# A change to a kernel

A Trainium2 kernel in Tile. Each change is traced through the code before it is run; then its result is given, and at the end why.

## The inputs

From the reference program:

~~~python
D_MODEL = 1024
BATCH = 1
SEQ = 2048
DEPTH = 1
ATTN_HEADS = 4
ATTN_HEAD_DIM = 64
ATTN_V_DIM = 2 * ATTN_HEAD_DIM
ATTN_WIDTH = ATTN_HEADS * ATTN_V_DIM
QK_COLS = ATTN_HEADS * 2 * ATTN_HEAD_DIM
Q_BLOCK = 128
CONV_CHANNELS = D_MODEL // 2
CONV_WIDTH = 31
N_BRANCHES = 2
IN_COLS = 2 * QK_COLS + ATTN_WIDTH + 2 * CONV_CHANNELS + N_BRANCHES * D_MODEL
N_GROUPS = 4
EXPERTS_PER_GROUP = 8
N_EXPERTS = N_GROUPS * EXPERTS_PER_GROUP
EXPERT_FF = D_MODEL // 2
TOP_K = 2
MOE_BLOCK = 128
PLE_DIM = 256
EPS = 1e-6
kernel_name = "hybrid_diffattn_conformer_hmoe_block"
~~~

The reference program's inputs, by name, type and shape:

~~~text
x: float32 [1, 2048, 1024]
p: float32 [1, 1, 2048, 256]
norm_mix: float32 [1, 1024]
w_in: float32 [1, 1024, 4608]
b_conv_in: float32 [1, 1024]
b_gate: float32 [1, 2048]
q_norm: float32 [1, 2, 64]
k_norm: float32 [1, 2, 64]
lambda_q1: float32 [1, 64]
lambda_k1: float32 [1, 64]
lambda_q2: float32 [1, 64]
lambda_k2: float32 [1, 64]
subln: float32 [1, 128]
w_attn_out: float32 [1, 512, 1024]
conv_w: float32 [1, 31, 512]
conv_b: float32 [1, 512]
conv_ln_g: float32 [1, 512]
conv_ln_b: float32 [1, 512]
w_conv_out: float32 [1, 512, 1024]
b_conv_out: float32 [1, 1024]
w_o: float32 [1, 1024, 1024]
norm_ffn: float32 [1, 1024]
w_router_group: float32 [1, 1024, 4]
b_router_group: float32 [1, 4]
w_router_expert: float32 [1, 1024, 32]
b_router_expert: float32 [1, 32]
w1: float32 [1, 32, 1024, 512]
w3: float32 [1, 32, 1024, 512]
w2: float32 [1, 32, 512, 1024]
norm_ple: float32 [1, 1024]
w_ple_gate: float32 [1, 1024, 1024]
b_ple_gate: float32 [1, 1024]
w_ple_proj: float32 [1, 256, 1024]
~~~

## The kernel

This version passes the check below. Parts that the changes do not touch are left out, as marked.

~~~python
import math
from contextlib import ExitStack
import numpy as np
import concourse.bass as bass
import concourse.tile as tile
from concourse import mybir
F32 = mybir.dt.float32
F32R = mybir.dt.float32r
BF16 = mybir.dt.bfloat16
I32 = mybir.dt.int32
AF = mybir.ActivationFunctionType
ALU = mybir.AluOpType
AX = mybir.AxisListType
PSUM = bass.MemoryType.PSUM
DRAM = bass.MemoryType.DRAM
P = 128
S = 2048
D = 1024
NT = S // P
NK = D // P
H = 4
HD = 64
C = 512
CW = 31
EPS = 1e-6
LAM_INIT = 0.8 - 0.6 * math.exp(0.0)
NE = 32
NG = 4
EPG = 8
FF = 512
HALF = 1024
HT = HALF // P
NSTAT = 2 * NE
NBLK = NSTAT + 48
PADS = 64
PV = {}
# ... lines 37 to 43 left out
NPV = _o
def f32(ap):
    return ap.bitcast(F32)
class K:
    def __init__(self, tc, A, out, stop=None):
        self.tc, self.nc, self.A, self.out = tc, tc.nc, A, out
        self.stop = stop
    def split(self, hi, lo, x, lo_eng=None):
        nc = self.nc
        nc.scalar.activation(hi, x, AF.Copy)
        (lo_eng or nc.vector).tensor_tensor(lo, x, f32(hi), ALU.subtract)
    def mm3(self, ps, lh, ll, rh, rl, start, stop):
        nc = self.nc
        nc.tensor.matmul(ps, lh, rh, start=start, stop=False)
        nc.tensor.matmul(ps, lh, rl, start=False, stop=False)
        nc.tensor.matmul(ps, ll, rh, start=False, stop=stop)
    def pv(self, name, j=0, n=1):
        a = PV[name][0] + j
        return self.pvt[:, a : a + n]
    def build(self):
        tc, nc = self.tc, self.nc
        with ExitStack() as ctx:
            cp = ctx.enter_context(tc.tile_pool(name="const", bufs=1))
            self.dr = ctx.enter_context(tc.tile_pool(name="scratch", bufs=1, space=DRAM))
            self.consts(cp)
            dr = self.dr
            self.QH = dr.tile([H, P, S], F32R, name="QH")
            self.QL = dr.tile([H, P, S], F32R, name="QL")
            self.KH = dr.tile([H, P, S], F32R, name="KH")
            self.KL = dr.tile([H, P, S], F32R, name="KL")
            self.V = dr.tile([H, P, NT, 2, P], F32R, name="V")
            self.G = dr.tile([16, P, S], F32, name="G")
            self.AT = dr.tile([4, P, S], F32, name="AT")
            self.HD = dr.tile([S, D], F32, name="HD")
            self.T = dr.tile([S + PADS, D], F32, name="T")
            self.Y = dr.tile([2 * (S + PADS), D], F32, name="Y")
            self.ctx = ctx
            self.CT = dr.tile([4, P, S], F32, name="CT")
            for st in ("mix", "keep", "attn", "merge", "route", "moe", "ple"):
                getattr(self, st)()
                if self.stop == st:
                    break
    def keep(self):
        cp = self.ctx.enter_context(self.tc.tile_pool(name="keep", bufs=1))
        self.L = cp.tile([P, NT, NG + NE], F32, name="L")
        self.wt = cp.tile([P, NT, 2], F32, name="wt")
        self.dst = cp.tile([P, NBLK], I32, name="dst")
        self.idx = cp.tile([P, NBLK], I32, name="idx")
        self.cnt = cp.tile([1, NE], I32, name="cnt")
        self.eid = cp.tile([1, NE], I32, name="eid")
        self.nov = cp.tile([1, NE], I32, name="nov")
        self.ovb = cp.tile([1, NE], I32, name="ovb")
    def consts(self, cp):
        nc, A = self.nc, self.A
        self.pvt = cp.tile([P, NPV], F32, name="pvt")
        nc.sync.dma_start(self.pvt, A["pv"])
        self.bc = cp.tile([P, 36 + 4 * HD], F32, name="bc")
        nc.sync.dma_start(self.bc, A["bc"])
        self.tokm = cp.tile([P, 2 * NT + 1], F32, name="tokm")
        nc.sync.dma_start(self.tokm, A["tokm"])
        cst = cp.tile([P, 4, P], F32, name="cst")
        nc.sync.dma_start(cst, A["cst"])
        self.ident = cst[:, 0, :]
        self.maskb = cp.tile([P, P], BF16, name="maskb")
        nc.vector.tensor_copy(self.maskb, cst[:, 1, :])
        self.identb = cp.tile([P, P], BF16, name="identb")
        nc.vector.tensor_copy(self.identb, cst[:, 0, :])
        self.trib = cp.tile([P, P], BF16, name="trib")
        nc.vector.tensor_copy(self.trib, cst[:, 2, :])
        self.iota = cst[:, 3, :]
        self.onesb = cp.tile([P, P], BF16, name="onesb")
        nc.vector.memset(self.onesb, 1.0)
        self.ones1 = cp.tile([P, 1], F32, name="ones1")
        nc.vector.memset(self.ones1, 1.0)
        self.eps = cp.tile([P, 1], F32, name="eps")
        nc.vector.memset(self.eps, EPS)
        self.qg8 = cp.tile([P, 1], F32, name="qg8")
        nc.vector.tensor_scalar_mul(self.qg8, self.pv("qg"), 1.0 / math.sqrt(HD))
        self.zero = cp.tile([P, P], F32, name="zero")
        nc.vector.memset(self.zero, 0.0)
    def rstd(self, pool, ss, shape, n, tag, bufs=None):
        nc = self.nc
        std = pool.tile(shape, F32, name=tag + "_std", tag=tag + "_std", bufs=bufs)
        nc.scalar.activation(std, ss, AF.Sqrt, bias=self.eps, scale=1.0 / n)
        nc.vector.reciprocal(std, std)
        return std
    def mix(self):
        tc, nc, A = self.tc, self.nc, self.A
        with ExitStack() as ctx:
            up = ctx.enter_context(tc.tile_pool(name="u", bufs=1))
            wp = ctx.enter_context(tc.tile_pool(name="w", bufs=4))
            sp = ctx.enter_context(tc.tile_pool(name="sp", bufs=2))
            cvp = ctx.enter_context(tc.tile_pool(name="cv", bufs=1))
            pp = ctx.enter_context(tc.tile_pool(name="pp", bufs=4, space=PSUM))
            px = ctx.enter_context(tc.tile_pool(name="px", bufs=4, space=PSUM))
            self.up, self.sp, self.pp, self.px, self.cvp = up, sp, pp, px, cvp
            self.avg512 = cvp.tile([P, P], F32, name="avg512")
            nc.vector.memset(self.avg512, 1.0 / C)
            self.halo = cvp.tile([P, 4, CW - 1], F32, name="halo")
            def weights(src, cols):
                hs, ls = [], []
                for q in range(2):
                    raw = wp.tile([P, 4, 384], F32, name="wraw", tag="wraw", bufs=2)[:, :, :cols]
                    nc.sync.dma_start(raw, src[q])
                    wh = wp.tile([P, 4, 384], F32R, name="wh", tag="wh")[:, :, :cols]
                    wl = wp.tile([P, 4, 384], F32R, name="wl", tag="wl")[:, :, :cols]
                    self.split(wh, wl, raw)
                    hs += [wh[:, i, :] for i in range(4)]
                    ls += [wl[:, i, :] for i in range(4)]
                return hs, ls
# ... lines 154 to 157 left out
            def fetch(st):
                kind, _, j = st
                if kind == "head":
                    return weights(A["wqkv"][j], 384)
                return weights(A["wcg"][j + (4 if kind == "gate" else 0)], 256)
            u, stats, w, self.taps = None, None, None, []
            for i, st in enumerate(steps):
                kind, hf, j = st
                t0 = hf * HALF
                if kind == "conv" and j == 0:
                    u = self.mix_u(t0)
                    co = cvp.tile([P, 4, HALF], F32, name="co", tag="co")
# ... lines 170 to 177 left out
    def pump(self, n):
        for f in self.taps[:n]:
            f()
        self.taps = self.taps[n:]
    def mix_u(self, t0):
        nc, A, sp, px = self.nc, self.A, self.sp, self.px
        uh = [self.up.tile([P, HALF], F32R, name=f"uh{k}", tag=f"uh{k}") for k in range(NK)]
        ul = [self.up.tile([P, HALF], F32R, name=f"ul{k}", tag=f"ul{k}") for k in range(NK)]
        for n in range(2):
            ss = sp.tile([P, 4], F32, name="ss", tag="ss")
            a = t0 + n * 512
            for t in range(4):
                xt = sp.tile([P, D], F32, name="xt", tag="xt")
# ... lines 191 to 193 left out
            R = px.tile([P, 512], F32, name="R", tag="px")
# ... lines 195 to 199 left out
            for k in range(NK):
                xT = sp.tile([P, 512], F32, name="xT", tag="xT")
# ... lines 202 to 205 left out
    def channel_major(self, w, u, c, n):
        ps = self.pp.tile([P, 512], F32, name="ps", tag="ps")
        cs, ns = slice(c * P, (c + 1) * P), slice(n * 512, (n + 1) * 512)
        for k in range(NK):
            self.mm3(ps, w[0][k][:, cs], w[1][k][:, cs], u[0][k][:, ns], u[1][k][:, ns], k == 0, k == NK - 1)
        return ps
    def mix_conv(self, j, t0, w, u, co):
        nc, sp = self.nc, self.sp
        cb = sp.tile([P, CW - 1 + HALF], F32, name="cb", tag="cb", bufs=3)
# ... lines 215 to 218 left out
        for n in range(2):
            pg = self.channel_major(w, u, 1, n)
            pa = self.channel_major(w, u, 0, n)
            sg = sp.tile([P, 512], F32, name="sg", tag="sg", bufs=3)
# ... lines 223 to 229 left out
        def tap(i):
            wi = self.pvt[:, cw + i : cw + i + 1]
            if i == 0:
                nc.vector.tensor_scalar(acc, cb[:, 0:HALF], wi, self.pv("conv_b", j), ALU.mult, ALU.add)
            else:
                nc.vector.scalar_tensor_tensor(acc, cb[:, i : i + HALF], wi, acc, ALU.mult, ALU.add)
        self.taps += [lambda i=i: tap(i) for i in range(CW)]
        self.pump(8)
    def mix_gate(self, j, t0, w, u):
        nc, sp = self.nc, self.sp
        for c in range(2):
            for n in range(2):
                ps = self.channel_major(w, u, c, n)
                sg = sp.tile([P, 512], F32, name="sg", tag="sg", bufs=3)
                nc.scalar.activation(sg, ps, AF.Sigmoid, bias=self.pv("b_gate", 2 * j + c))
                nc.scalar.dma_start(self.G[2 * j + c, :, t0 + n * 512 : t0 + (n + 1) * 512], sg)
                self.pump(2)
    def mix_head(self, h, t0, w, u):
        nc, sp, px = self.nc, self.sp, self.px
        (wh, wl), (uh, ul) = w, u
        for g in range(2):
            qk = sp.tile([P, 4, 256], F32, name="qk", tag="qk")
            ss = sp.tile([P, 4, 4], F32, name="qkss", tag="qkss")
            vt = sp.tile([P, 4, 2, P], F32R, name="vt", tag="vt")
            for i in range(4):
                ps = self.pp.tile([P, 512], F32, name="ps", tag="ps")[:, :384]
                ts = slice((g * 4 + i) * P, (g * 4 + i + 1) * P)
                for k in range(NK):
                    self.mm3(ps, uh[k][:, ts], ul[k][:, ts], wh[k], wl[k], k == 0, k == NK - 1)
                nc.scalar.copy(qk[:, i, :], ps[:, :256])
                sq = sp.tile([P, 256], F32, name="sq", tag="sq")
# ... lines 261 to 268 left out
            tq = px.tile([P, 512], F32, name="tq", tag="px")
            tk = px.tile([P, 512], F32, name="tk", tag="px")
            for i in range(4):
                qn = sp.tile([P, 256], F32, name="qn", tag="qn")
                nc.gpsimd.tensor_tensor(
                    qn.rearrange("p (s d) -> p s d", d=HD),
                    qk[:, i, :].rearrange("p (s d) -> p s d", d=HD),
# ... lines 276 to 279 left out
                nc.tensor.transpose(tk[:, i * P : (i + 1) * P], qn[:, P:], self.ident)
            cs = slice(t0 + g * 512, t0 + (g + 1) * 512)
            for ps, gain, DH, DL in ((tq, self.qg8, self.QH, self.QL), (tk, self.pv("kg"), self.KH, self.KL)):
                hi = sp.tile([P, 512], F32R, name="qhi", tag="qhi")
                lo = sp.tile([P, 512], F32R, name="qlo", tag="qlo")
                nc.scalar.activation(hi, ps, AF.Copy, scale=gain)
                nc.vector.scalar_tensor_tensor(lo, ps, gain, f32(hi), ALU.mult, ALU.subtract)
                nc.scalar.dma_start(f32(DH[h, :, cs]), f32(hi))
                nc.scalar.dma_start(f32(DL[h, :, cs]), f32(lo))
    def mix_ln(self, co, t0):
        nc, sp, px = self.nc, self.sp, self.px
        for n in range(2):
            s = slice(n * 512, (n + 1) * 512)
            pm = px.tile([P, 512], F32, name="pm", tag="px")
            for j in range(4):
                nc.tensor.matmul(pm, self.avg512, co[:, j, s], start=j == 0, stop=j == 3)
            pvar = px.tile([P, 512], F32, name="pvar", tag="px")
            for j in range(4):
                nc.vector.tensor_tensor(co[:, j, s], co[:, j, s], pm, ALU.subtract)
                sq = sp.tile([P, 512], F32, name="lnsq", tag="sg", bufs=3)
# ... lines 300 to 302 left out
            for j in range(4):
                y = sp.tile([P, 512], F32, name="lny", tag="sg", bufs=3)
# ... lines 305 to 307 left out
    def attn(self):
        tc, nc = self.tc, self.nc
        with ExitStack() as ctx:
            kp = ctx.enter_context(tc.tile_pool(name="kv", bufs=2))
            ap = ctx.enter_context(tc.tile_pool(name="ap", bufs=4))
            sp = ctx.enter_context(tc.tile_pool(name="asp", bufs=2))
            pS = ctx.enter_context(tc.tile_pool(name="pS", bufs=2, space=PSUM))
            pT = ctx.enter_context(tc.tile_pool(name="pT", bufs=2, space=PSUM))
            pO = ctx.enter_context(tc.tile_pool(name="pO", bufs=1, space=PSUM))
            self.ap_, self.asp, self.pS, self.pT, self.pO = ap, sp, pS, pT, pO
            neglam = sp.tile([P, 1], F32, name="neglam", bufs=1)
            pr = sp.tile([P, 2, HD], F32, name="lampr", bufs=1)
            lam2 = sp.tile([P, 2], F32, name="lam2", bufs=1)
# ... lines 321 to 327 left out
            sub8 = sp.tile([P, 1], F32, name="sub8", bufs=1)
            nc.vector.tensor_scalar_mul(sub8, self.pv("subln"), 1.0 - LAM_INIT)
            todo = None
            for h in range(H):
                Kt = kp.tile([P, 2, S], F32R, name="Kt", tag="K")
                Vt = kp.tile([P, NT, 2, P], F32R, name="Vt", tag="V")
                for m in range(2):
                    ms = slice(m * HD, (m + 1) * HD)
                    nc.sync.dma_start(f32(Kt[:HD, m, :]), f32(self.KH[h, ms, :]))
                    nc.sync.dma_start(f32(Kt[HD:, m, :]), f32(self.KL[h, ms, :]))
                nc.sync.dma_start(f32(Vt), f32(self.V[h]))
                O = sp.tile([P, S], F32, name="O", tag="O")
                pst = pO.tile([P, NT], F32, name="pst", tag="st")
                for hf in range(2):
                    Qt = kp.tile([P, 4, HALF], F32R, name="Qt", tag="Q")
                    for m in range(2):
                        for l, src in enumerate((self.QH, self.QL)):
                            v = f32(src[h, m * HD : (m + 1) * HD, hf * HALF : (hf + 1) * HALF])
                            nc.sync.dma_start(f32(Qt[:HD, 2 * m + l, :]), v)
                            nc.sync.dma_start(f32(Qt[HD:, 2 * m + l, :]), v)
                    for g in range(4):
                        probs = self.attn_probs(hf * 4 + g, g * 256, Qt, Kt)
                        if todo:
                            todo()
                        todo = lambda h=h, g=hf * 4 + g, probs=probs, Vt=Vt, O=O, pst=pst: (
                            self.attn_out(g, probs, Vt, O, pst), g == 7 and self.attn_norm(h, O, pst, sub8))
            todo()
    def attn_norm(self, h, O, pst, sub8):
        nc = self.nc
        r = self.rstd(self.asp, pst, [P, NT], P, "sub")
        for g in range(4):
            R = self.pT.tile([P, 512], F32, name="aR", tag="tp")
# ... lines 360 to 367 left out
    def attn_probs(self, g, q0, Qt, Kt):
        nc, sp = self.nc, self.asp
        nch = (2 * g + 4) // 4
        nm = sp.tile([P, 2, 2, 4], F32, name="nm", tag="nm")
        sums = sp.tile([P, 2, 2, 4], F32, name="sums", tag="sums")
        ps_ = []
        for qi in range(2):
            i = 2 * g + qi
            pr = self.ap_.tile([P, 2, S], F32, name="pr", tag="pr")
            ps_.append(pr)
            for c in range(nch):
                w = min(4, i + 1 - 4 * c) * P
                n = max(w, 256)
                sc = self.pS.tile([P, 2, 512], F32, name="sc", tag="sc")
                qs = slice(q0 + qi * P, q0 + (qi + 1) * P)
                for m in range(2):
                    ks = Kt[:, m, c * 512 : c * 512 + n]
                    last = c == nch - 1
                    nc.tensor.matmul(sc[:, m, :n], Qt[:, 2 * m, qs], ks, start=True, stop=False)
                    nc.tensor.matmul(sc[:, m, :n], Qt[:, 2 * m + 1, qs], ks, start=False, stop=not last)
                    if last:
                        nc.tensor.matmul(sc[:, m, w - P : w], self.identb, self.maskb, start=False, stop=True)
# ... lines 390 to 395 left out
        s = sp.tile([P, 2, 2, 4], F32, name="s", tag="s")
        tot = sp.tile([P, 2, 2], F32, name="tot", tag="tot")
        if nch > 1:
            f = sp.tile([P, 2, 2, 4], F32, name="f", tag="f")
# ... lines 400 to 407 left out
            nc.vector.tensor_tensor(sv, fv, tot.unsqueeze(3).to_broadcast([P, 2, 2, nch]), ALU.mult)
        else:
            nc.vector.reciprocal(s[:, :, :, 0], sums[:, :, :, 0])
            nc.vector.tensor_scalar_mul(s[:, :, 1, 0], s[:, :, 1, 0], self.neglam)
        for qi in range(2):
            i = 2 * g + qi
            for c in range(nch):
                cs = slice(c * 512, c * 512 + min(4, i + 1 - 4 * c) * P)
                p0, p1 = ps_[qi][:, 0, cs], ps_[qi][:, 1, cs]
                if c % 2:
                    nc.scalar.activation(p1, p1, AF.Copy, scale=s[:, qi, 1, c : c + 1])
                else:
                    nc.vector.tensor_scalar_mul(p1, p1, s[:, qi, 1, c : c + 1])
                nc.vector.scalar_tensor_tensor(p0, p0, s[:, qi, 0, c : c + 1], p1, ALU.mult, ALU.add)
        return ps_
    def attn_out(self, g, ps_, Vt, O, pst):
        nc, sp = self.nc, self.asp
        po = self.pO.tile([P, 256], F32, name="po", tag="po")
        for b in range(g + 1):
            tp = self.pT.tile([P, 2, 256], F32, name="tp", tag="tp")
            for j in range(2):
                for qi in range(2):
                    kt = 2 * b + j
                    src = ps_[qi][:, 0, kt * P : (kt + 1) * P] if kt <= 2 * g + qi else self.zero
                    nc.tensor.transpose(tp[:, j, qi * P : (qi + 1) * P], src, self.ident)
            ah = sp.tile([P, 2, 256], F32R, name="ah", tag="ah", bufs=3)
            al = sp.tile([P, 2, 256], F32R, name="al", tag="al", bufs=3)
            self.split(ah, al, tp)
            for j in range(2):
                kt = 2 * b + j
                self.mm3(po, Vt[:, kt, 0, :], Vt[:, kt, 1, :], ah[:, j, :], al[:, j, :], kt == 0, kt == 2 * g + 1)
        nc.scalar.copy(O[:, g * 256 : (g + 1) * 256], po)
        sq = sp.tile([P, 256], F32, name="asq", tag="asq")
# ... lines 441 to 443 left out
    def merge(self):
        tc, nc, A = self.tc, self.nc, self.A
        with ExitStack() as ctx:
            wp = ctx.enter_context(tc.tile_pool(name="mw", bufs=3))
            mp = ctx.enter_context(tc.tile_pool(name="mm", bufs=1))
            sp = ctx.enter_context(tc.tile_pool(name="msp", bufs=2))
            pp = ctx.enter_context(tc.tile_pool(name="mpp", bufs=4, space=PSUM))
            px = ctx.enter_context(tc.tile_pool(name="mpx", bufs=2, space=PSUM))
            pr = ctx.enter_context(tc.tile_pool(name="mpr", bufs=1, space=PSUM))
            gffn = mp.tile([P, D], F32, name="gffn")
            nc.sync.dma_start(gffn, A["g_ffn"])
            wr = mp.tile([P, NK, 36], F32, name="wr")
            nc.sync.dma_start(wr, A["wr"])
            for k in range(NK):
                nc.sync.dma_start(self.T[S:, k * P : (k + 1) * P], self.zero[:PADS, :])
            steps = [(q, s) for q in range(4) for s in range(8)]
            def fetch(i):
                q, s = steps[i]
                raw = wp.tile([P, 2048], F32, name="mraw", tag="mraw", bufs=2)
                nc.sync.dma_start(raw, A["wac"][s] if s < 4 else A["wo"][s - 4])
                wh = wp.tile([P, 2048], F32R, name="mwh", tag="mwh")
                wl = wp.tile([P, 2048], F32R, name="mwl", tag="mwl")
                self.split(wh, wl, raw)
                return wh, wl
            def branch(src, q, tag):
                hi = mp.tile([P, 4, 512], F32R, name=tag + "h", tag=tag + "h")
                lo = mp.tile([P, 4, 512], F32R, name=tag + "l", tag=tag + "l")
                for j in range(4):
                    raw = sp.tile([P, 512], F32, name="braw", tag="braw", bufs=3)
                    nc.sync.dma_start(raw, src[j, :, q * 512 : (q + 1) * 512])
                    self.split(hi[:, j, :], lo[:, j, :], raw)
                return hi, lo
            w = fetch(0)
            bq = [branch(self.AT, 0, "ba"), branch(self.CT, 0, "bc")]
            for i, (q, st) in enumerate(steps):
# ... lines 479 to 481 left out
                if st == 0:
                    br = bq
                    mh = mp.tile([P, NK, 512], F32R, name="mh", tag="mh")
                    ml = mp.tile([P, NK, 512], F32R, name="ml", tag="ml")
                    hq = mp.tile([P, 4, D], F32, name="hq", tag="hq", bufs=2)
                    for t in range(4):
                        a = q * 512 + t * P
                        nc.sync.dma_start(hq[:, t, :], A["x"][a : a + P, :])
                if st < 4:
                    wh, wl = (x.rearrange("p (j m k c) -> p j m k c", j=2, m=2, k=4) for x in cur)
                    for jj in range(2):
                        j = st * 2 + jj
                        ga = sp.tile([P, 2, 512], F32, name="ga", tag="ga")
                        for m in range(2):
                            nc.sync.dma_start(ga[:, m, :], self.G[m * 8 + j, :, q * 512 : (q + 1) * 512])
                        y = []
                        for m in range(2):
                            ps = pp.tile([P, 512], F32, name="mps", tag="mps")
                            for k in range(4):
                                self.mm3(
                                    ps, wh[:, jj, m, k, :], wl[:, jj, m, k, :], br[m][0][:, k, :], br[m][1][:, k, :], k == 0, k == 3
                                )
                            y.append(ps)
                        nc.vector.tensor_tensor(ga[:, 0, :], y[0], ga[:, 0, :], ALU.mult)
                        nc.vector.scalar_tensor_tensor(ga[:, 1, :], y[1], self.pv("b_co", j), ga[:, 1, :], ALU.add, ALU.mult)
                        nc.gpsimd.tensor_tensor(ga[:, 0, :], ga[:, 0, :], ga[:, 1, :], ALU.add)
                        self.split(mh[:, j, :], ml[:, j, :], ga[:, 0, :])
                    if st == 3 and q < 3:
                        bq = [branch(self.AT, q + 1, "ba"), branch(self.CT, q + 1, "bc")]
                else:
                    cc = st - 4
                    wh, wl = (x.rearrange("p (k c) -> p k c", k=NK) for x in cur)
                    for t in range(4):
                        ps = pp.tile([P, 512], F32, name="mps", tag="mps")[:, :256]
                        ts = slice(t * P, (t + 1) * P)
                        for k in range(NK):
                            self.mm3(ps, mh[:, k, ts], ml[:, k, ts], wh[:, k, :], wl[:, k, :], k == 0, k == NK - 1)
                        hs = hq[:, t, cc * 256 : (cc + 1) * 256]
                        nc.vector.tensor_tensor(hs, ps, hs, ALU.add)
                if st == 7:
                    self.merge_tail(q, hq, gffn, wr, sp, px, pr)
    def merge_tail(self, q, hq, gffn, wr, sp, px, pr):
        nc = self.nc
        ss = sp.tile([P, 4], F32, name="hss", tag="hss")
        for t in range(4):
            a = q * 512 + t * P
            junk = sp.tile([P, D], F32, name="tt", tag="tt")
# ... lines 529 to 531 left out
        for t in range(4):
            a = q * 512 + t * P
            tt = sp.tile([P, D], F32, name="tt", tag="tt")
            nc.vector.scalar_tensor_tensor(tt, hq[:, t, :], r[:, t : t + 1], gffn, ALU.mult, ALU.mult)
            nc.scalar.dma_start(self.T[a : a + P, :], tt)
            tT = sp.tile([P, NK, P], F32, name="tT", tag="tT")
            for g in range(2):
                ps = px.tile([P, 512], F32, name="tps", tag="tps")
# ... lines 540 to 542 left out
            lp = pr.tile([P, 36], F32, name="lp", tag="lp")
            for k in range(NK):
                nc.tensor.matmul(lp, tT[:, k, :], wr[:, k, :], start=k == 0, stop=k == NK - 1)
            nc.vector.tensor_tensor(self.L[:, q * 4 + t, :], lp, self.bc[:, :36], ALU.add)
    def route(self):
        tc, nc = self.tc, self.nc
        V = nc.vector
        with ExitStack() as ctx:
            rp = ctx.enter_context(tc.tile_pool(name="rt", bufs=1))
            pp = ctx.enter_context(tc.tile_pool(name="rps", bufs=1, space=PSUM))
            n = 0
            def new(*shape, dt=F32):
                nonlocal n
                n += 1
                return rp.tile([P, *shape], dt, name=f"r{n}")
            def bc(ap, shape, axis):
                return ap.unsqueeze(axis).to_broadcast([P, *shape])
            def first(vals, top, k):
                eq, c, o = new(NT, k), new(NT, k), new(NT, k)
                V.tensor_tensor(eq, vals, bc(top, (NT, k), 2), ALU.is_equal)
                io = bc(self.iota[:, :k], (NT, k), 1)
                V.tensor_scalar(c, eq, -64.0, 64.0, ALU.mult, ALU.add)
                V.tensor_tensor(c, c, io, ALU.add)
                i = new(NT)
                V.tensor_reduce(i, c, AX.X, ALU.min)
                V.tensor_tensor(o, io, bc(i, (NT, k), 2), ALU.is_equal)
                return o
            L = self.L
# ... lines 571 to 607 left out
            E = []
# ... lines 609 to 614 left out
            pre = pp.tile([P, NT, NE], F32, name="pre")
            tot = pp.tile([P, NT, NE], F32, name="tot")
# ... lines 617 to 650 left out
            for k in range(2):
                for dst, src in ((pk, pos), (ek, bc(slot, (NT, NE), 1)), (ok, bc(a, (NT, NE), 1))):
                    tmp = new(NT, NE)
                    V.tensor_tensor(tmp, E[k], src, ALU.mult)
                    V.tensor_reduce(dst[:, :, k], tmp, AX.X, ALU.add)
            pi, bi, mi = new(NT, 2, dt=I32), new(NT, 2, dt=I32), new(NT, 2, dt=I32)
# ... lines 657 to 669 left out
            V.tensor_tensor(own[:1], bc(slot, (NE, NE), 1)[:1], bc(self.iota[:, :NE], (NE, NE), 2)[:1], ALU.is_equal)
            for dst, src in ((self.eid, self.iota[:, :NE]), (self.cnt, cnt), (self.nov, nbf), (self.ovb, a)):
                nc.gpsimd.tensor_tensor(pick[:1], own[:1], bc(src, (NE, NE), 1)[:1], ALU.mult)
                red = new(NE)
                V.tensor_reduce(red[:1], pick[:1], AX.X, ALU.add)
                V.tensor_copy(dst, red[:1])
            pi_ = pp.tile([P, NBLK], F32, name="pidx")
            for t in range(NT):
                for k in range(2):
                    oh = rp.tile([P, P], F32, name="oh", tag="oh", bufs=4)
                    V.tensor_scalar(oh, self.iota, mf[:, t, k : k + 1], None, ALU.is_equal)
                    ob = rp.tile([P, NBLK], F32, name="ob", tag="ob", bufs=4)
                    V.tensor_scalar(ob, self.iota[:, :NBLK], blk[:, t, k : k + 1], self.tokm[:, 2 * t + k : 2 * t + k + 1], ALU.is_equal, ALU.mult)
# ... lines 683 to 688 left out
    def moe(self):
        tc, nc, A = self.tc, self.nc, self.A
        ET = mybir.EngineType
        ctx = self.ctx
        self.wp = ctx.enter_context(tc.tile_pool(name="ew", bufs=8))
        self.ep = ctx.enter_context(tc.tile_pool(name="ep", bufs=2))
        self.eu = ctx.enter_context(tc.tile_pool(name="eu", bufs=4, space=PSUM))
        self.et = ctx.enter_context(tc.tile_pool(name="et", bufs=2, space=PSUM))
        self.ed = ctx.enter_context(tc.tile_pool(name="ed", bufs=2, space=PSUM))
        engines = [ET.PE, ET.Activation, ET.DVE, ET.Pool, ET.SP]
        col = lambda t, b: t[:, b : b + 1]
        w = [self.chunk(A["w13"][0, c]) for c in range(4)] + [self.chunk(A["w2"][0, c]) for c in range(2)]
# ... lines 701 to 704 left out
        with tc.manual_schedule(engines={ET.SP}):
            for e in range(NE):
                nw, more = [], e + 1 < NE
                if more:
                    ne = val(self.eid, e + 1, 0, NE - 1, [ET.SP])
                    src = [A["w13"][bass.ds(ne, 1), c] for c in range(4)] + [A["w2"][bass.ds(ne, 1), c] for c in range(2)]
                    nw = [self.chunk(src[c]) for c in range(2)]
                def early():
                    nonlocal xs1, xt1
                    xt1 = self.turned(xs1)
                    if more:
                        xs1 = self.gather(col(self.idx, 2 * e + 3))
                def late():
                    nonlocal xs0, xt
                    if more:
                        xt = self.turned(xs0)
                    if e + 2 < NE:
                        xs0 = self.gather(col(self.idx, 2 * e + 4))
                xt1 = None
                self.block(w, xt, col(self.dst, 2 * e), early, late)
                n = val(self.cnt, e, 0, S)
                with tc.If(n > P):
                    g = self.ep.tile([P, D], F32, name="g", tag="y", bufs=3)
# ... lines 728 to 738 left out
                if more:
                    nw += [self.chunk(s_) for s_ in src[2:]]
                w = nw
    def column(self, t, b, tag):
        c = self.ep.tile([P, 1], I32, name=tag, tag=tag)
        self.nc.gpsimd.tensor_copy(c, t[:, bass.ds(b, 1)])
        return c
    def chunk(self, src, lo_eng=None):
        nc = self.nc
        raw = self.wp.tile([P, 2048], F32, name="eraw", tag="eraw", bufs=2)
        nc.sync.dma_start(raw, src)
        wh = self.wp.tile([P, 2048], F32R, name="ewh", tag="ewh")
        wl = self.wp.tile([P, 2048], F32R, name="ewl", tag="ewl")
        for i in range(2):
            c = slice(i * 1024, (i + 1) * 1024)
            self.split(wh[:, c], wl[:, c], raw[:, c], lo_eng)
        return wh, wl
    def gather(self, idx, xs=None):
        if xs is None:
            xs = self.ep.tile([P, D], F32, name="xs", tag="xs", bufs=3)
        self.nc.gpsimd.indirect_dma_start(
            out=xs, out_offset=None, in_=self.T[:, :], in_offset=bass.IndirectOffsetOnAxis(ap=idx, axis=0)
        )
        return xs
    def turned(self, x, into=None):
        nc = self.nc
        if into is None:
            into = tuple(self.ep.tile([P, NK, P], F32R, name=n, tag=n) for n in ("xh", "xl"))
        xh, xl = into
        for g in range(2):
            ps = self.et.tile([P, 512], F32, name="tps", tag="et")
            for k in range(4):
                c = g * 4 + k
                nc.tensor.transpose(ps[:, k * P : (k + 1) * P], x[:, c * P : (c + 1) * P], self.ident)
            s = slice(g * 4, g * 4 + 4)
            self.split(xh[:, s, :], xl[:, s, :], ps.rearrange("p (k c) -> p k c", k=4))
        return xh, xl
    def block(self, w, xt, dst, early=lambda: None, late=lambda: None, y=None):
        nc, ep = self.nc, self.ep
        xh, xl = xt
        def up(f, m):
            wh, wl = (x.rearrange("p (k c) -> p k c", k=NK) for x in w[2 * f + m])
            ps = self.eu.tile([P, 256], F32, name="ups", tag="eu")
            for k in range(NK):
                self.mm3(ps, xh[:, k, :], xl[:, k, :], wh[:, k, :], wl[:, k, :], k == 0, k == NK - 1)
            return ps
        def gated(u, v):
            hd = ep.tile([P, 256], F32, name="hd", tag="hd")
            nc.scalar.activation(hd, u, AF.Silu)
            nc.vector.tensor_tensor(hd, hd, v, ALU.mult)
            return hd
        def turn(hd):
            ps = self.et.tile([P, 512], F32, name="hps", tag="et")[:, :256]
            for k in range(2):
                nc.tensor.transpose(ps[:, k * P : (k + 1) * P], hd[:, k * P : (k + 1) * P], self.ident)
            hh = ep.tile([P, 256], F32R, name="hh", tag="hh")
            hl = ep.tile([P, 256], F32R, name="hl", tag="hl")
            self.split(hh, hl, ps)
            return hh, hl
        def down(f, n, ht):
            wh, wl = (x.rearrange("p (k c) -> p k c", k=2) for x in w[4 + f])
            for k in range(2):
                ks, ns = slice(k * P, (k + 1) * P), slice(n * 512, (n + 1) * 512)
                self.mm3(yd[n], ht[0][:, ks], ht[1][:, ks], wh[:, k, ns], wl[:, k, ns], f == 0 and k == 0, f == 1 and k == 1)
        h0 = gated(up(0, 0), up(0, 1))
        early()
        u = up(1, 0)
        t0 = turn(h0)
        h1 = gated(u, up(1, 1))
        yd = [self.ed.tile([P, 512], F32, name="yd", tag="ed") for _ in range(2)]
        down(0, 0, t0)
        t1 = turn(h1)
        down(0, 1, t0)
        late()
        down(1, 0, t1)
        down(1, 1, t1)
        if y is None:
            y = ep.tile([P, D], F32, name="y", tag="y", bufs=3)
        nc.scalar.copy(y[:, :512], yd[0])
        nc.scalar.copy(y[:, 512:], yd[1])
        nc.gpsimd.indirect_dma_start(
            out=self.Y[:, :], out_offset=bass.IndirectOffsetOnAxis(ap=dst, axis=0), in_=y, in_offset=None
        )
    def ple(self):
        nc, A, ep = self.nc, self.A, self.ep
        wg = [self.chunk(A["wpg"][c]) for c in range(4)]
        wq, wql = (x.rearrange("p (k c) -> p k c", k=2) for x in self.chunk(A["wpp"]))
        gb = self.wp.tile([P, 2, D], F32, name="gb", tag="eraw", bufs=2)
        nc.sync.dma_start(gb, A["gbple"])
        for t in range(NT):
            a = t * P
            h2 = ep.tile([P, D], F32, name="h2", tag="h2")
            nc.sync.dma_start(h2, self.HD[a : a + P, :])
            for k in range(2):
                ys = ep.tile([P, D], F32, name="ys", tag="xs", bufs=3)
                nc.sync.dma_start(ys, self.Y[:, :].rearrange("(s k) d -> s k d", k=2)[a : a + P, k, :])
                nc.vector.scalar_tensor_tensor(h2, ys, self.wt[:, t, k : k + 1], h2, ALU.mult, ALU.add)
            hn = ep.tile([P, D], F32, name="hn", tag="y", bufs=3)
            ss = ep.tile([P, 1], F32, name="pss", tag="pss")
            nc.scalar.activation(hn, h2, AF.Square, accum_out=ss)
            r = self.rstd(ep, ss, [P, 1], D, "p")
            nc.vector.scalar_tensor_tensor(hn, h2, r, gb[:, 0, :], ALU.mult, ALU.mult)
            xh, xl = self.turned(hn)
            pt = ep.tile([P, 2, P], F32, name="pt", tag="hd")
            nc.sync.dma_start(pt, A["pT"][t])
            ph = ep.tile([P, 2, P], F32R, name="ph", tag="hh")
            pl = ep.tile([P, 2, P], F32R, name="pl", tag="hl")
            self.split(ph, pl, pt)
            pd = []
            for n in range(2):
                ps = self.ed.tile([P, 512], F32, name="pd", tag="ed")
                for k in range(2):
                    ns = slice(n * 512, (n + 1) * 512)
                    self.mm3(ps, ph[:, k, :], pl[:, k, :], wq[:, k, ns], wql[:, k, ns], k == 0, k == 1)
                pd.append(ps)
            sg = ep.tile([P, D], F32, name="psg", tag="y", bufs=3)
            for c in range(4):
                wh, wl = (x.rearrange("p (k c) -> p k c", k=NK) for x in wg[c])
                ps = self.eu.tile([P, 256], F32, name="gps", tag="eu")
                for k in range(NK):
                    self.mm3(ps, xh[:, k, :], xl[:, k, :], wh[:, k, :], wl[:, k, :], k == 0, k == NK - 1)
                cs = slice(c * 256, (c + 1) * 256)
                nc.vector.tensor_tensor(sg[:, cs], ps, gb[:, 1, cs], ALU.add)
                nc.scalar.activation(sg[:, cs], sg[:, cs], AF.Sigmoid)
            for n in range(2):
                ns = slice(n * 512, (n + 1) * 512)
                nc.vector.tensor_tensor(sg[:, ns], sg[:, ns], pd[n], ALU.mult)
            nc.gpsimd.tensor_tensor(sg, sg, h2, ALU.add)
            nc.scalar.dma_start(self.out[a : a + P, :], sg)
def layout(inputs):
    a = {k: np.asarray(v)[0] for k, v in inputs.items()}
    f = np.ascontiguousarray
    x = a["x"]
    w = a["w_in"].reshape(2, 4, P, -1)
    def cols(*parts):
        return np.concatenate([w[..., i : i + n] for i, n in parts], -1).transpose(0, 2, 1, 3)
    def pc(v):
        return v.reshape(-1, P).T
    pv = np.concatenate([
        pc(a["norm_mix"]), pc(a["b_conv_in"]), pc(a["b_gate"]), pc(a["q_norm"].reshape(-1)), pc(a["k_norm"].reshape(-1)),
        pc(a["subln"]), a["conv_w"].reshape(CW, 4, P).transpose(2, 1, 0).reshape(P, -1), pc(a["conv_b"]), pc(a["conv_ln_g"]),
        pc(a["conv_ln_b"]), pc(a["b_conv_out"]), pc(a["norm_ple"]),
    ], 1)
    i = np.arange(P, dtype=np.float32)
    cst = np.stack([
        np.eye(P), np.where(i[None, :] <= i[:, None], 0.0, -1e30), i[:, None] < i[None, :], np.broadcast_to(i, (P, P)),
    ], 1).astype(np.float32)
    def bcast(*vs):
        v = np.concatenate(vs)
        return np.broadcast_to(v, (P, v.size))
    we, wc = a["w_attn_out"].reshape(4, P, 4, 2, P), a["w_conv_out"].reshape(4, P, 4, 2, P)
    w13 = np.stack([a["w1"], a["w3"]], 1).reshape(NE, 2, NK, P, 2, 256)
    out = {
        "tokm": np.concatenate([
            (np.arange(2 * S, dtype=np.float32) - 2 * S).reshape(NT, P, 2).transpose(1, 0, 2).reshape(P, -1), i[:, None],
        ], 1),
        "wac": np.stack([we, wc]).transpose(3, 2, 4, 0, 1, 5).reshape(4, P, 2048),
        "wo": a["w_o"].reshape(NK, P, 4, 256).transpose(2, 1, 0, 3).reshape(4, P, 2048),
        "g_ffn": bcast(a["norm_ffn"]),
        "wr": np.concatenate([a["w_router_group"], a["w_router_expert"]], 1).reshape(NK, P, 36).transpose(1, 0, 2),
        "w13": w13.transpose(0, 4, 1, 3, 2, 5).reshape(NE, 4, P, 2048),
        "w2": a["w2"].reshape(NE, 2, 2, P, D).transpose(0, 1, 3, 2, 4).reshape(NE, 2, P, 2048),
        "wpg": a["w_ple_gate"].reshape(NK, P, 4, 256).transpose(2, 1, 0, 3).reshape(4, P, 2048),
        "wpp": a["w_ple_proj"].reshape(2, P, D).transpose(1, 0, 2).reshape(P, 2048),
        "gbple": np.stack([bcast(a["norm_ple"]), bcast(a["b_ple_gate"])], 1),
        "pT": a["p"][0].reshape(NT, P, 2, P).transpose(0, 3, 2, 1),
        "bc": bcast(a["b_router_group"], a["b_router_expert"], a["lambda_q1"], a["lambda_k1"], a["lambda_q2"], a["lambda_k2"]),
        "x": x, "xT": f(x.T), "pv": f(pv), "cst": f(cst),
        "wqkv": np.stack([cols((h * P, P), (512 + h * P, P), (1024 + h * P, P)) for h in range(H)]),
        "wcg": np.stack([cols((1536 + j * P, P), (2048 + j * P, P)) for j in range(4)]
                        + [cols((2560 + j * 256, 256)) for j in range(8)]),
    }
    return {k: f(v) for k, v in out.items()}
def body(tc, A, out, stop=None):
    k = K(tc, A, out, stop)
    k.build()
    return k
def kernel(**inputs):
    import concourse.bacc as bacc
    from concourse.bass_utils import run_bass_kernel_spmd
    nc = bacc.Bacc("TRN2", target_bir_lowering=False, num_devices=1)
    arrays = {f"in_{k}": v for k, v in layout(inputs).items()}
    A = {k[3:]: nc.dram_tensor(k, v.shape, mybir.dt.from_np(v.dtype), kind="ExternalInput").ap() for k, v in arrays.items()}
    out = nc.dram_tensor("out", (S, D), F32, kind="ExternalOutput").ap()
    with tile.TileContext(nc) as tc:
        body(tc, A, out)
    r = run_bass_kernel_spmd(nc, [arrays], core_ids=[0])
    return r.results[0]["out"].reshape(1, S, D)
~~~

## The check

Each version is built for the chip and then run in the instruction-level simulator with its race detector on. The run must end, and the outputs must be finite and agree with the reference within bounds. A version can fail by a data race, a semaphore race, a deadlock, NaN or inf, wrong values, a read of memory that it has not written, or a refusal by the build. The simulator fills memory that was never written with NaN and refuses most reads of bytes that still belong to an earlier tile. Tile gives a tile its slot at its first write; tiles of one tag take their slots in the order in which the code first writes them, while other ready work may be reordered; a deadlock over slots is found when the kernel is built. The race detector takes semaphore waits and drains, with what follows from them, as order. Queue order serves between TensorE's matmuls and transposes, except in the row-tile case below; on another engine it does not order a compute instruction's write after an earlier compute instruction's read, whatever the distance. It also counts as data races, when nothing orders them, two engines on one PSUM bank and 32-partition quadrant, reads included; two matmuls from different row tiles of one tiling mode into one bank and quadrant; and two Pool instructions in which different Q7 cores both read or both write the same 16 partitions, the cores being counted from each operand's start partition. A wait on an engine's compute instruction covers its earlier compute instructions. Most reads of SBUF or PSUM bytes last written under another tensor's name are refused, padding included.

## Change 1, to the kernel above

~~~diff
--- before.py
+++ after.py
@@ -690,14 +690,14 @@
         tc, nc, A = self.tc, self.nc, self.A
         ET = mybir.EngineType
         ctx = self.ctx
-        self.wp = ctx.enter_context(tc.tile_pool(name="ew", bufs=8))
+        self.wp = ctx.enter_context(tc.tile_pool(name="ew", bufs=16))
         self.ep = ctx.enter_context(tc.tile_pool(name="ep", bufs=2))
         self.eu = ctx.enter_context(tc.tile_pool(name="eu", bufs=4, space=PSUM))
         self.et = ctx.enter_context(tc.tile_pool(name="et", bufs=2, space=PSUM))
         self.ed = ctx.enter_context(tc.tile_pool(name="ed", bufs=2, space=PSUM))
         engines = [ET.PE, ET.Activation, ET.DVE, ET.Pool, ET.SP]
         col = lambda t, b: t[:, b : b + 1]
-        w = [self.chunk(A["w13"][0, c]) for c in range(4)] + [self.chunk(A["w2"][0, c]) for c in range(2)]
+        w = [self.unit(A["we"][0, c]) for c in range(12)]
         xs0, xs1 = self.gather(col(self.idx, 0)), self.gather(col(self.idx, 1))
         xt = self.turned(xs0)
         xs0 = self.gather(col(self.idx, 2))
@@ -707,8 +707,8 @@
                 nw, more = [], e + 1 < NE
                 if more:
                     ne = val(self.eid, e + 1, 0, NE - 1, [ET.SP])
-                    src = [A["w13"][bass.ds(ne, 1), c] for c in range(4)] + [A["w2"][bass.ds(ne, 1), c] for c in range(2)]
-                    nw = [self.chunk(src[c]) for c in range(2)]
+                    src = [A["we"][bass.ds(ne, 1), c] for c in range(12)]
+                    nw = [self.unit(src[c]) for c in range(4)]
                 def early():
                     nonlocal xs1, xt1
                     xt1 = self.turned(xs1)
@@ -737,22 +737,21 @@
                                 self.gather(self.column(self.idx, b, "ix"), g)
                                 self.block(w, self.turned(g, xt1), self.column(self.dst, b, "dx"), y=g)
                 if more:
-                    nw += [self.chunk(s_) for s_ in src[2:]]
+                    nw += [self.unit(src[c], nc.gpsimd if c in self.pool_units else nc.vector) for c in range(4, 12)]
                 w = nw
     def column(self, t, b, tag):
         c = self.ep.tile([P, 1], I32, name=tag, tag=tag)
         self.nc.gpsimd.tensor_copy(c, t[:, bass.ds(b, 1)])
         return c
-    def chunk(self, src, lo_eng=None):
+    def unit(self, src, lo_eng=None):
         nc = self.nc
-        raw = self.wp.tile([P, 2048], F32, name="eraw", tag="eraw", bufs=2)
+        raw = self.wp.tile([P, 1024], F32, name="eraw", tag="eraw", bufs=5)
         nc.sync.dma_start(raw, src)
-        wh = self.wp.tile([P, 2048], F32R, name="ewh", tag="ewh")
-        wl = self.wp.tile([P, 2048], F32R, name="ewl", tag="ewl")
-        for i in range(2):
-            c = slice(i * 1024, (i + 1) * 1024)
-            self.split(wh[:, c], wl[:, c], raw[:, c], lo_eng)
+        wh = self.wp.tile([P, 1024], F32R, name="ewh", tag="ewh")
+        wl = self.wp.tile([P, 1024], F32R, name="ewl", tag="ewl")
+        self.split(wh, wl, raw, lo_eng)
         return wh, wl
+    pool_units = (9, 11)
     def gather(self, idx, xs=None):
         if xs is None:
             xs = self.ep.tile([P, D], F32, name="xs", tag="xs", bufs=3)
@@ -777,10 +776,10 @@
         nc, ep = self.nc, self.ep
         xh, xl = xt
         def up(f, m):
-            wh, wl = (x.rearrange("p (k c) -> p k c", k=NK) for x in w[2 * f + m])
             ps = self.eu.tile([P, 256], F32, name="ups", tag="eu")
             for k in range(NK):
-                self.mm3(ps, xh[:, k, :], xl[:, k, :], wh[:, k, :], wl[:, k, :], k == 0, k == NK - 1)
+                wh, wl = (x[:, k % 4 * 256 : (k % 4 + 1) * 256] for x in w[4 * f + 2 * m + k // 4])
+                self.mm3(ps, xh[:, k, :], xl[:, k, :], wh, wl, k == 0, k == NK - 1)
             return ps
         def gated(u, v):
             hd = ep.tile([P, 256], F32, name="hd", tag="hd")
@@ -796,10 +795,10 @@
             self.split(hh, hl, ps)
             return hh, hl
         def down(f, n, ht):
-            wh, wl = (x.rearrange("p (k c) -> p k c", k=2) for x in w[4 + f])
             for k in range(2):
+                wh, wl = w[8 + 2 * f + k]
                 ks, ns = slice(k * P, (k + 1) * P), slice(n * 512, (n + 1) * 512)
-                self.mm3(yd[n], ht[0][:, ks], ht[1][:, ks], wh[:, k, ns], wl[:, k, ns], f == 0 and k == 0, f == 1 and k == 1)
+                self.mm3(yd[n], ht[0][:, ks], ht[1][:, ks], wh[:, ns], wl[:, ns], f == 0 and k == 0, f == 1 and k == 1)
         h0 = gated(up(0, 0), up(0, 1))
         early()
         u = up(1, 0)
@@ -821,13 +820,14 @@
         )
     def ple(self):
         nc, A, ep = self.nc, self.A, self.ep
-        wg = [self.chunk(A["wpg"][c]) for c in range(4)]
-        wq, wql = (x.rearrange("p (k c) -> p k c", k=2) for x in self.chunk(A["wpp"]))
-        gb = self.wp.tile([P, 2, D], F32, name="gb", tag="eraw", bufs=2)
-        nc.sync.dma_start(gb, A["gbple"])
+        wq = [self.unit(A["wpp"][k]) for k in range(2)]
+        wg = [[self.unit(A["wpg"][c, i]) for i in range(2)] for c in range(4)]
+        gb = [self.wp.tile([P, D], F32, name=f"gb{i}", tag="eraw", bufs=5) for i in range(2)]
+        for i in range(2):
+            nc.sync.dma_start(gb[i], A["gbple"][i])
         for t in range(NT):
             a = t * P
-            h2 = ep.tile([P, D], F32, name="h2", tag="h2")
+            h2 = self.wp.tile([P, D], F32, name="h2", tag="ewl")
             nc.sync.dma_start(h2, self.HD[a : a + P, :])
             for k in range(2):
                 ys = ep.tile([P, D], F32, name="ys", tag="xs", bufs=3)
@@ -837,7 +837,7 @@
             ss = ep.tile([P, 1], F32, name="pss", tag="pss")
             nc.scalar.activation(hn, h2, AF.Square, accum_out=ss)
             r = self.rstd(ep, ss, [P, 1], D, "p")
-            nc.vector.scalar_tensor_tensor(hn, h2, r, gb[:, 0, :], ALU.mult, ALU.mult)
+            nc.vector.scalar_tensor_tensor(hn, h2, r, gb[0], ALU.mult, ALU.mult)
             xh, xl = self.turned(hn)
             pt = ep.tile([P, 2, P], F32, name="pt", tag="hd")
             nc.sync.dma_start(pt, A["pT"][t])
@@ -849,16 +849,16 @@
                 ps = self.ed.tile([P, 512], F32, name="pd", tag="ed")
                 for k in range(2):
                     ns = slice(n * 512, (n + 1) * 512)
-                    self.mm3(ps, ph[:, k, :], pl[:, k, :], wq[:, k, ns], wql[:, k, ns], k == 0, k == 1)
+                    self.mm3(ps, ph[:, k, :], pl[:, k, :], wq[k][0][:, ns], wq[k][1][:, ns], k == 0, k == 1)
                 pd.append(ps)
             sg = ep.tile([P, D], F32, name="psg", tag="y", bufs=3)
             for c in range(4):
-                wh, wl = (x.rearrange("p (k c) -> p k c", k=NK) for x in wg[c])
                 ps = self.eu.tile([P, 256], F32, name="gps", tag="eu")
                 for k in range(NK):
-                    self.mm3(ps, xh[:, k, :], xl[:, k, :], wh[:, k, :], wl[:, k, :], k == 0, k == NK - 1)
+                    wh, wl = (x[:, k % 4 * 256 : (k % 4 + 1) * 256] for x in wg[c][k // 4])
+                    self.mm3(ps, xh[:, k, :], xl[:, k, :], wh, wl, k == 0, k == NK - 1)
                 cs = slice(c * 256, (c + 1) * 256)
-                nc.vector.tensor_tensor(sg[:, cs], ps, gb[:, 1, cs], ALU.add)
+                nc.vector.tensor_tensor(sg[:, cs], ps, gb[1][:, cs], ALU.add)
                 nc.scalar.activation(sg[:, cs], sg[:, cs], AF.Sigmoid)
             for n in range(2):
                 ns = slice(n * 512, (n + 1) * 512)
@@ -887,7 +887,7 @@
         v = np.concatenate(vs)
         return np.broadcast_to(v, (P, v.size))
     we, wc = a["w_attn_out"].reshape(4, P, 4, 2, P), a["w_conv_out"].reshape(4, P, 4, 2, P)
-    w13 = np.stack([a["w1"], a["w3"]], 1).reshape(NE, 2, NK, P, 2, 256)
+    w13 = np.stack([a["w1"], a["w3"]], 1).reshape(NE, 2, 2, 4, P, 2, 256)
     out = {
         "tokm": np.concatenate([
             (np.arange(2 * S, dtype=np.float32) - 2 * S).reshape(NT, P, 2).transpose(1, 0, 2).reshape(P, -1), i[:, None],
@@ -896,11 +896,12 @@
         "wo": a["w_o"].reshape(NK, P, 4, 256).transpose(2, 1, 0, 3).reshape(4, P, 2048),
         "g_ffn": bcast(a["norm_ffn"]),
         "wr": np.concatenate([a["w_router_group"], a["w_router_expert"]], 1).reshape(NK, P, 36).transpose(1, 0, 2),
-        "w13": w13.transpose(0, 4, 1, 3, 2, 5).reshape(NE, 4, P, 2048),
-        "w2": a["w2"].reshape(NE, 2, 2, P, D).transpose(0, 1, 3, 2, 4).reshape(NE, 2, P, 2048),
-        "wpg": a["w_ple_gate"].reshape(NK, P, 4, 256).transpose(2, 1, 0, 3).reshape(4, P, 2048),
-        "wpp": a["w_ple_proj"].reshape(2, P, D).transpose(1, 0, 2).reshape(P, 2048),
-        "gbple": np.stack([bcast(a["norm_ple"]), bcast(a["b_ple_gate"])], 1),
+        "we": np.concatenate([
+            w13.transpose(0, 5, 1, 2, 4, 3, 6).reshape(NE, 8, P, 1024), a["w2"].reshape(NE, 4, P, D),
+        ], 1),
+        "wpg": a["w_ple_gate"].reshape(2, 4, P, 4, 256).transpose(3, 0, 2, 1, 4).reshape(4, 2, P, 1024),
+        "wpp": a["w_ple_proj"].reshape(2, P, D),
+        "gbple": np.stack([bcast(a["norm_ple"]), bcast(a["b_ple_gate"])]),
         "pT": a["p"][0].reshape(NT, P, 2, P).transpose(0, 3, 2, 1),
         "bc": bcast(a["b_router_group"], a["b_router_expert"], a["lambda_q1"], a["lambda_k1"], a["lambda_q2"], a["lambda_k2"]),
         "x": x, "xT": f(x.T), "pv": f(pv), "cst": f(cst),
~~~

### Trace

1. Hunks in order.
 - Pool `ew` goes from `bufs=8` to `bufs=16`. The initial `w` becomes 12 `unit` calls on `A["we"][0, c]`.
 - In the expert loop `src` has 12 entries, and four units are loaded before the block.
 - After the If, units 4 to 11 are loaded, with `nc.gpsimd` for c in `pool_units`.
 - `chunk` becomes `unit`: tiles [P, 1024], `eraw` with `bufs=5`, one split per unit, and a class attribute `pool_units = (9, 11)`.
 - `up` and `down` use new indices into `w`.
 - `ple` makes `wq` two units, `wg` eight units and `gb` two `eraw` tiles. `h2` moves to `wp` under tag `ewl`, and the matmul operands follow.
 - `layout` builds `we`, `wpg`, `wpp` and `gbple` in new shapes.

2. Space, per partition. Before, `eraw` took 2 x 8192 = 16384 bytes, and `ewh` and `ewl` took 8 x 8192 = 65536 each, 147456 in all. After, `eraw` takes 5 x 4096 = 20480 and the other two 16 x 4096 = 65536 each, 151552 in all. That is 4096 more. `h2` leaves `ep`, where two buffers of 4096 made 8192. The net is 4096 bytes less, so the budget shrinks.

3. Layout of w1 and w3. The array is reshaped to (NE, m, kh, kk, P, f, 256), with row kh*512 + kk*128 + p. `transpose(0, 5, 1, 2, 4, 3, 6)` gives (NE, f, m, kh, P, kk, 256), which becomes (NE, 8, P, 1024) with unit 4f+2m+kh and column kk*256+c. The reader takes `w[4 * f + 2 * m + k // 4]` at `k % 4 * 256`. For f=0, m=0, k=0 this is unit 0, columns 0:256. For f=0, m=1, k=5 it is unit 3, columns 256:512, which is kh=1, kk=1, row 640 = 5*128. For f=1, m=1, k=7 it is unit 7, columns 768:1024. All agree.

4. Layout of w2. `reshape(NE, 4, P, D)` puts rows (2f+k)*128+p in unit 2f+k, and the concatenation places it at 8+2f+k. `down` reads `w[8 + 2 * f + k]` with columns `ns` of 1024. The old form split rows as (f, k, P), the same rows. The last access, f=1, k=1, is unit 11 of 12.

5. Layout for `ple`. `w_ple_gate` goes to (2, 4, P, 4, 256), and `transpose(3, 0, 2, 1, 4)` gives (c, kh, P, kk, 256). It is read as `wg[c][k // 4]` at `k % 4`, which matches. `wpp` is (2, P, D), so `wq[k][0][:, ns]` has row k*128+p. `gbple` is (2, P, D): `gb[0]` is the norm gain and `gb[1]` the bias, as the two halves were. The dynamic slice `A["we"][bass.ds(ne, 1), c]` has shape [1, P, 1024], the old [1, P, 2048] with the last dimension halved, and `ne` is bounded by NE - 1.

6. Do the weight slots deadlock in `moe`? At e=0, `w` holds 12 of 16 slots of `ewh`, and `nw` takes the last four. The block reads only `w`, as do the If bodies where printed. The remaining eight units are written after those in the code, so they wait on eight releases of old `w` units whose last readers all come earlier. At e=1, 12 current units plus up to four unreleased old ones fill 16; the early four take those old slots, whose readers also precede. The middle trip repeats this. At e=31 `more` is false and nothing is loaded. No wait points forward in code order.

7. Do the raw slots block SP, whose order is manual? The early units use four of five `eraw` slots, each released after its split. The post-If loads of units 4 to 11 recycle the five; unit 9's slot frees after the Pool subtract, which needs only the raw tile, `ewh` and an `ewl` slot. Its Pool neighbours are gathers, scatters and If work. A gather of the next expert needs an `xs` slot freed by earlier transposes, and these do not need units 9 or 11. The block of e+1 needs those units in `down`, after `early`. A cycle would need a dependency against code order, and none appears. Lines 701 to 704 and 728 to 738 are left out, so the body of the If and `val` are partly unseen.

8. Is the Pool split legal? `self.split(wh, wl, raw, lo_eng)` runs `tensor_tensor` on `raw`, `f32(hi)` and `lo`, all SBUF. The Trainium skill's PSUM page bars GpSimd only from PSUM, and none is touched. All three operands start at partition 0 and span 128, so each Q7 core keeps its own 16 partitions against the other Pool accesses. The order hi (ScalarE), lo (Pool), matmul (TensorE) is a tile dependency that Tile turns into semaphores.

9. Is the float32r output of Pool a refusal? The subtract is elementwise, with two 4-byte inputs and a 4-byte output. The GPSIMD page lists elementwise `tensor_tensor` add among its operations and says the ordinary path computes in fp32. No printed constraint refuses it; float32r on Pool in particular is something the Trainium skill does not say, which leaves a small residue of doubt.

10. `ple` slots. Ten units take ten `ewh` and ten `ewl` slots. Expert 31 holds 12 of 16, so the first four fit and the others wait on its last block, traced earlier. `h2` at t=0 comes after all ten `ewl` writes. Do sixteen `h2` tiles collide with weights that live until t=15? Tile allocates slots from a free pool, so `h2` uses the six slots not held; t=6 reuses the slot of a finished `h2`. Only strict rotation would make t=6 wait on `wq`, and allocation from free slots closes that.

11. `h2` contents. `nc.sync.dma_start(h2, ...)` writes all 4096 bytes per partition before any read, under its own name, although the slot earlier held float32r data. Both types are 4 bytes and the shapes are equal. `gb[i]` in `eraw` follows ten raws; three slots remain for nothing further, and both `gb` tiles stay to the end. Each is wholly written by its DMA.

12. PSUM and accumulation. `up`, `down` and the gate keep their start and stop flags, and the same tags and banks; only the weight operands change. The generator `(x[:, ...] for x in w[...])` unpacks at once inside the loop, so `k` is current. `pool_units` is read as `self.pool_units`, a class attribute defined before any instance is used. No printed call of `chunk` remains.

13. Weighing. No fault was followed to a failure. The riskiest new access is `h2` under tag `ewl` beside ten long-lived weight tiles; sixteen buffers less ten, with free-slot allocation, closes it. The float32r Pool write is the other small doubt. The forecast is that the version passes.

Verdict before the run: it passes the check (chance of passing: 84 in 100).

### Result

The version passed the check.

## Why change 1 passed

A near version was refused by the build:

~~~text
ValueError: Not enough space for pool "ep" with 54.25 kb per partition, max_allocated=0 in MemoryType.SB. There was 50.4375 kb per partition left
  Pool allocated at kernel.py:694
  line 925, in kernel: body(tc, A, out)
  line 915, in body: k.build()
  line 65, in build: with ExitStack() as ctx:
~~~

From that version to this one:

~~~diff
--- before.py
+++ after.py
@@ -828,5 +828,5 @@
         for t in range(NT):
             a = t * P
-            h2 = ep.tile([P, D], F32, name="h2", tag="h2")
+            h2 = self.wp.tile([P, D], F32, name="h2", tag="ewl")
             nc.sync.dma_start(h2, self.HD[a : a + P, :])
             for k in range(2):
~~~

The tightest place is SBUF space. With 16 buffers of 4096 bytes for `ewh` and for `ewl` and 5 for `eraw`, pool `ew` takes 151552 bytes per partition, against 147456 before, so 4 KiB less is left for `ep`.

The near version kept `h2 = ep.tile([P, D], F32, name="h2", tag="h2")`. That tag costs 2 x 4096 = 8192 bytes, and the message gives `ep` 54.25 kb against 50.4375 left, short by 3.8125. Without the tag `ep` needs 46.25 and 4.1875 remain. In the earlier passing kernel the smaller `ew` left 54.4375, so the same `h2` line fitted by 0.1875.

`h2 = self.wp.tile([P, D], F32, name="h2", tag="ewl")` adds no space: a [P, 1024] F32 tile fills one existing 4096-byte slot. Ten of the 16 `ewl` slots hold `wq` and `wg` to the last trip; six serve the 16 `h2` tiles in turn. Each `h2` is wholly written by its DMA before it is read.

The deciding rule is the message's: a pool must fit in the bytes left in its partition. The language's slot rule, that one tag shares `bufs` slots, makes the reuse free.

On a chip. No chip run of this version is shown, and a pass in the simulator leaves that open.

The trace in hindsight. The forecast was right. Step 2 decided it: `ew` grows by 4096 bytes, `ep` loses 8192, and the net is 4096 less. Recounted, these agree with the message: 3.8125 kb short with `h2` in `ep`, 4.1875 spare without. Step 10 closed the slot question that the move opens, with ten weight slots held and six for `h2`.

Step 7 rested partly on left-out lines in the If body and `val`. The pass settles for the checker that the build accepts the Pool subtract into a float32r tile, step 9's doubt, and that no slot deadlock arises in steps 6, 7 and 10. Step 13 named the `h2` slot as riskiest but did not say how near the space limit lay.

To carry over. When a change raises a pool's `bufs` or tile sizes, add up each tag of it and of the pools opened after it. A tile moved into an existing tag costs no space if it fits the slot size, but the slots left beside its long-lived tiles must then be counted.
